# A change to a kernel

A Trainium2 kernel in raw Bass. Each change is traced through the code before it is run; then its result is given, and at the end why.

## The inputs

From the reference program:

~~~python
D_MODEL = 1024
BATCH = 1
SEQ = 256
DEPTH = 1
N_MEM = 256
ATTN_HEADS = 8
ATTN_HEAD_DIM = D_MODEL // 16
DILATED_PATTERNS = ((128, 1), (512, 4), (2048, 16))
RET_HEADS = 4
RET_QK_DIM = D_MODEL // 16
RET_V_DIM = D_MODEL // 8
RET_CHUNK = 128
RET_BASE_EXP = 5
ATTN_WIDTH = ATTN_HEADS * ATTN_HEAD_DIM
RET_QK_WIDTH = RET_HEADS * RET_QK_DIM
RET_V_WIDTH = RET_HEADS * RET_V_DIM
MIX_WIDTH = ATTN_WIDTH + RET_V_WIDTH
IN_PROJ_COLS = 3 * ATTN_WIDTH + 2 * RET_QK_WIDTH + 2 * RET_V_WIDTH
MEM_HEADS = 4
MEM_HEAD_DIM = D_MODEL // MEM_HEADS
N_GROUPS = 4
EXPERTS_PER_GROUP = 8
N_EXPERTS = N_GROUPS * EXPERTS_PER_GROUP
EXPERT_TOP_K = 2
EXPERT_FF = D_MODEL // 2
MOE_BLOCK = 128
NORM_EPS = 1e-6
GN_EPS = 1e-5
NEG_INF = -1e30
DEPTH_2 = 2
HEAD_DIM = 64
BLK = 128
GRID_W = 64
WIN_HEADS = 4
WIN_KV_HEADS = 2
WINDOW = 128
MLA_HEADS = 4
MLA_Q_RANK = 256
MLA_KV_RANK = 128
MLA_NOPE = 64
MLA_ROPE = 32
MLA_V = 64
AX_HEADS = 4
AX_KV_HEADS = 2
DIFF_HEADS = 4
DIFF_QK = 32
def setup_inputs(seed=0):
    out = dict(first_inputs(seed))
    for name, value in second_inputs(seed + 1).items():
        if name != "x":
            out[name + "_2"] = value
    return out
def setup_inputs(seed=0):
    import zlib
    import numpy as np
    out = dict(_drawn_inputs(seed))
    spreads = {}
    factors = {'attn_q_norm_w': 2.729,
     'mem_q_norm_w': 3.449,
     'mem_k_norm_w': 3.367,
     'win_sink_2': 8.0,
     'mla_q_norm_2': 8.0,
     'mla_kv_norm_2': 8.0,
     'ax_q_norm_2': 8.0,
     'ax_k_norm_2': 8.0,
     'diff_subln_2': 8.0}
    for name, (base, spread) in spreads.items():
        noise = np.random.default_rng([zlib.crc32(name.encode()), seed]).standard_normal(out[name].shape)
        drawn = base * np.exp(spread * noise) if base else spread * noise
        out[name] = jnp.asarray(drawn.astype(out[name].dtype))
    for name, factor in factors.items():
        out[name] = (out[name] * factor).astype(out[name].dtype)
    return out
~~~

## The kernel

This version passes the check below. Parts that the changes do not touch are left out, as marked.

~~~python
from contextlib import ExitStack
import numpy as np
import concourse.bass as bass
from concourse import mybir
F32 = mybir.dt.float32
F32R = mybir.dt.float32r
I32 = mybir.dt.int32
ALU = mybir.AluOpType
ACT = mybir.ActivationFunctionType
X = mybir.AxisListType.X
P = 128
S = 256
NT = S // P
D = 1024
# ... lines 15 to 38 left out
B0, C0, A0, D0 = 0, 416, 928, 1440
QW, KVW, ROPE = 256, 128, 32
BH, BQ = 4, 96
N_CONST = 8
# ... lines 43 to 47 left out
TURN = 6 * TEAM
# ... lines 49 to 51 left out
class Steps:
    def __init__(self, eng, sem):
        self.eng, self.sem, self.n, self.base = eng, sem, 0, 0
# ... lines 55 to 66 left out
def build(nc, d_x, d_mem, d_w1, d_we, d_wf, d_w2, d_cT1, d_row1, d_wr, d_cT2, d_row2, d_ln, d_tab, d_bias, d_out):
    ctx = ExitStack()
    with ctx:
        here = [16640]
        def at(name, offset, shape, dt=F32):
            return nc.alloc_sbuf_tensor_at(name, shape, dt, offset=offset)
        def sb(name, shape, dt=F32):
            size = int(np.prod(shape[1:])) * 4
            offset = here[0]
            here[0] += -(-size // 32) * 32
            return at(name, offset, shape, dt)
        ring = sb("ring", [P, SLOTS * CH])
        x = sb("x", [P, NT, D])
        xT_at = here[0]
# ... lines 81 to 86 stand in the diff
        iota = sb("iota", [P, S])
        rel_at = here[0]
        rel = sb("rel", [P, 2, NT, S])
# ... lines 90 to 97 left out
        zeros = sb("zeros", [P, 512], mybir.dt.bfloat16)
        minus_half = sb("minus_half", [P, 8])
        grows = sb("grows", [P, P])
        gcol = sb("gcol", [P, 3 * LAYERS, 2, KD])
        last_turn = sb("last_turn", [P, 1], I32)
        last_pair_at = sb("last_pair_at", [P, 1], I32)
        work = here[0]
        assert work + 59680 + 6144 <= nc.sbuf_usable_end, (work, nc.sbuf_usable_end)
        slot = [ring[:, s * CH:(s + 1) * CH] for s in range(SLOTS)]
# ... lines 107 to 112 stand in the diff
        xTl0 = at("xTl0", work + 45056, [P, KD, S], F32R)
        xTl1 = at("xTl1", work + 24576, [P, KD, S], F32R)
        mTh = at("mTh", 16640 + 10 * 4 * CH, [P, KD, S], F32R)
# ... lines 116 to 118 left out
        high2 = [[at("high2_0", xT_at, [P, CH], F32R)[:], at("high2_1", work + 28672, [P, CH], F32R)[:]],
# ... lines 120 to 153 left out
        hh = [at(f"hh{i}", bias_at + i * 1024, [P, S], F32R) for i in range(2)]
        hl = [at(f"hl{i}", bias_at + 2048 + i * 1024, [P, S], F32R) for i in range(2)]
        sg = at("sg", bias_at + 4096, [P, 2, S])
        hf = at("hf", bias_at + 6144, [P, 2, S])
        ln = at("ln", bias_at + 8192, [P, 2, D])
        proj2 = at("proj2", work, [P, NT, PROJ2])
        qkT2 = at("qkT2", work + 17664, [P, 18, S])
        def block2(n):
            return n + 12 if n < 4 else n - 4 if n < 16 else n
        cT = at("cT", work + 36096, [P, 3, S])
        qm = at("qm", work + 39168, [P, NT, BH, BQ])
        km = at("km", work + 42240, [P, NT, BH, BQ])
        vm = at("vm", work + 45312, [P, NT, BH, 64])
        cat2 = at("cat2", work + 47360, [P, NT, D])
        catTh = at("catTh", bias_at, [P, KD, S], F32R)
# ... lines 169 to 173 left out
        bank = [ctx.enter_context(nc.psum_tensor(f"bank{i}", [P, 512], F32)) for i in range(8)]
        def sem(name):
            return ctx.enter_context(nc.semaphore(name))
        first_in = sem("first_in")
        consts_in = sem("consts_in")
# ... lines 179 to 186 left out
        bias_in = sem("bias_in")
# ... lines 188 to 197 left out
        d_used = sem("d_used")
# ... lines 199 to 271 left out
        xc_ok = sem("xc_ok")
        xf_ok = sem("xf_ok")
        xp_ok = sem("xp_ok")
        xk_ok = sem("xk_ok")
        pre_ok = sem("pre_ok")
        z_ok = sem("z_ok")
        ss, rs = small[:, 0:2], small[:, 4:6]
        rs_sq, rsm = small[:, 2:4], small[:, 6:8]
        ssk = small[:, 236:244].rearrange("p (h t) -> p h t", t=NT)
        rsk = small[:, 244:252].rearrange("p (h t) -> p h t", t=NT)
        ssq = small[:, 8:40].rearrange("p (t h) -> p t h", t=NT)
        rsq = small[:, 40:72].rearrange("p (t h) -> p t h", t=NT)
# ... lines 284 to 292 left out
        nrd = small[:, 164:168].rearrange("p (b t) -> p b t", b=2)
        gs = small[:, 168:232]
        nmean, nmr = small[:, 232:233], small[:, 233:234]
# ... lines 296 to 304 stand in the diff
            return [T[first:first + n, blk, tok(i)] for i in range(NT)], T[first:first + n, blk, :]
        units1 = []
        for h in range(AH):
            rows = 64 * (h % 2)
            q, _ = head_rows(qkT, h // 2, rows, 64)
            _, k = head_rows(qkT, 4 + h // 2, rows, 64)
            c = 2 * AH * AD + h * AD
            units1.append(Unit([q], [k], [proj[:, t, c:c + AD] for t in range(NT)], AD ** -0.5,
                               cat[:, :, h * AD:(h + 1) * AD], bias=bias[:, h]))
        for h in range(MH):
            qs = [head_rows(mqT, 2 * h + b, 0, P)[0] for b in range(2)]
            ks = [head_rows(mkT, 2 * h + b, 0, P)[1] for b in range(2)]
            units1.append(Unit(qs, ks, [mkv[:, h, t] for t in range(NT)], MD ** -0.5,
                               cat[:, :, h * MD:(h + 1) * MD]))
        units2 = []
        for h in range(4):
            at_q, kv = [0, 2, 1, 3][h], h // 2
            q, _ = head_rows(qkT2, block2(at_q // 2), 64 * (at_q % 2), 64)
            _, k = head_rows(qkT2, block2(2), 64 * kv, 64)
            c = A0 + 384 + 64 * kv
            units2.append(Unit([q], [k], [proj2[:, t, c:c + 64] for t in range(NT)], 64 ** -0.5,
# ... lines 326 to 336 stand in the diff
            _, k = head_rows(qkT2, block2(7), 64 * kv, 64)
            c = C0 + 384 + 64 * kv
            units2.append(Unit([q], [k], [proj2[:, t, c:c + 64] for t in range(NT)], 1.0,
                               cat2[:, :, 512 + h * 64:512 + (h + 1) * 64]))
        for h in range(BH):
            q, _ = head_rows(qkT2, block2(10 + h), 0, BQ)
            _, k = head_rows(qkT2, block2(14 + h), 0, BQ)
            units2.append(Unit([q], [k], [vm[:, t, h, :] for t in range(NT)], 1.0,
                               cat2[:, :, 256 + h * 64:256 + (h + 1) * 64]))
        order = [0, 2, 1, 3, *range(4, 12), 12, 14, 13, 15, 16, 17, 18, 19]
        units2 = [units2[n] for n in order]
        for us, banks in ((units1[:AH], [0, 1] * (AH // 2)),
                          (units2, [0, 1] * 7 + [6, 0, 1, 6, 0, 1])):
            seen = {}
            for n, b in enumerate(banks):
                us[n].bank, us[n].after = b, seen.get(b)
                seen[b] = n
# ... lines 354 to 360 stand in the diff
        RING0 = 0
        def tiles_in(s):
            return range(s * CH // FTW, ((s + 1) * CH - 1) // FTW + 1)
# ... lines 364 to 378 left out
        class Run:
            def __init__(self, slots, lands, parts, highs, used, high, low_v, low_p, t, th):
                self.slots, self.lands, self.parts, self.highs = slots, lands, parts, highs
                self.used, self.high, self.low_v, self.low_p, self.t, self.th = used, high, low_v, low_p, t, th
# ... lines 383 to 401 left out
        def high1_of(act, n):
            act.wait_ge(d_land[n % SLOTS1], 16 * LANDS1[n])
            if n >= 2:
                act.wait_ge(d_used, n - 1)
            act.activation(high1[n % 2], slot[n % SLOTS1], ACT.Copy).then_inc(dh_ok, 1)
# ... lines 407 to 414 left out
        def run2(l, r):
            chunks = [range(0, PART2[3]), [PART2[4] + c for c in OUT_ORDER]][r]
            land = [dense_ready(l, c) for c in chunks]
            done = l * (DENSE2 - 1) + DENSE1 + r * PART2[3]
            low_v = l * (DENSE2 - 5) + (LOWV1 + r * (PART2[3] - 2))
            return Run([s for s, _ in land], [v for _, v in land], [[(4, D), (8, D), (9, W3)], [(4, D)]][r], high2[r],
                       l * DENSE2 + (DENSE1 + chunks[0]), done, low_v, l * 4 + (LOWP1 + 2 * r),
                       l * T2 + (T1 + [4, 19][r]), l * 4 + 20)
        def act_high(act, run, c):
            act.wait_ge(d_land[run.slots[c]], run.lands[c])
            if c >= 2:
                act.wait_ge(d_used, run.used + (c - 1))
            else:
                act.wait_ge(d_used, run.used)
            n = run.width(c)
            act.activation(run.highs[c % 2][:, 0:n], slot[run.slots[c]][:, 0:n], ACT.Copy).then_inc(dh_ok, 1)
# ... lines 431 to 441 left out
        def act_high_T(act, run, weights=None):
            for j in range(4):
                act.wait_ge(t_ps, run.t + (j + 1))
                if weights is None:
                    ins = act.activation(xTh[:, 2 * j:2 * j + 2].rearrange("p k s -> p (k s)"), bank[4 + j][:], ACT.Copy)
                else:
                    for b in range(2):
                        k = 2 * j + b
                        ins = act.activation(xTh[:, k], bank[4 + j][:, b * S:(b + 1) * S], ACT.Copy,
                                             scale=weights[:, k:k + 1])
# ... lines 452 to 471 left out
        def inverse_root(pool, dst):
            half = minus_half[:, 0:1]
            for _ in range(len(dst.shape) - 2):
                half = half.unsqueeze(1)
            pool.tensor_tensor(dst, dst, half.to_broadcast(list(dst.shape)), ALU.pow).then_inc(pow_ok, 1)
# ... lines 477 to 488 left out
        def pe_moe(pe, tokens):
# ... lines 490 to 499 left out
            pe.transpose(bank[5][:, 0:rows], grows[0:rows, :], ident[0:rows, 0:rows]).then_inc(gcol_ps, 1)
# ... lines 501 to 521 left out
            def weights_T(it):
                pe.wait_ge(m_oh, it * 2 + 2)
                for i in range(NT):
                    ins = pe.transpose(bank[7][:, tok(i)], ohg[:, i].rearrange("p e s -> p (e s)"), ident[:])
# ... lines 526 to 532 left out
            def turn(prev, t):
                it = t if prev is None else prev * 2 + (t + 2)
# ... lines 535 to 538 left out
                for e, part in TEAM_ORDER:
# ... lines 540 to 563 left out
                    pe.transpose(bank[7][:, 0:P], hmid[:, e % 2], ident[:]).then_inc(m_hp, 1)
# ... lines 565 to 596 left out
        def act_moe(act, st):
# ... lines 598 to 601 left out
            for j in (0, 2):
                act.wait_ge(t_ps, 34 + j + 1)
                for b in range(2):
                    k = 2 * j + b
                    ins = act.activation(xT[:, k], bank[T_MO[j]][:, b * S:(b + 1) * S], ACT.Copy, scale=colw[:, 8, k:k + 1])
                ins.then_inc(xa_ok, 1)
            act.wait_ge(x_ok, 2)
            act.activation(squared[:], x[:, 1], ACT.Square, accum_out=ss[:, 1:2]).then_inc(sumsq, 1)
            act.wait_ge(r_ok, 1)
            act.wait_ge(pow_ok, 14)
            for i in range(NT):
                ins = act.activation(gs[:, 5 * i:5 * i + 5], gs[:, 5 * i:5 * i + 5], ACT.Exp, scale=rs[:, i:i + 1])
            ins.then_inc(r_ex, 1)
            act.wait_ge(gcol_ps, 1)
            act.activation(gcol[:].rearrange("p j a k -> p (j a k)"), bank[5][:, 0:3 * LAYERS * 2 * KD], ACT.Copy).then_inc(gcol_ok, 1)
            def silu(it, e):
                act.wait_ge(e_used, it * 24 + LAST[e, "u"])
                act.activation(hact[:, e % 2], bank[4 + e % 2][:, 0:P], ACT.Silu).then_inc(m_sg, 1)
            def hidden_T(it, e):
                act.wait_ge(m_hp, it * 4 + (e + 1))
                act.activation(hTe[:, e % 2], bank[7][:, 0:P], ACT.Copy).then_inc(m_hT, 1)
            def out(it, e):
                out_rows(act, it, e, (0, 1), lambda o, i: act.activation(o, i, ACT.Copy), m_yA)
            def turn(it):
                act.wait_ge(m_st, it + 1)
                act.wait_ge(m_sc, it + 1)
                act.activation(sT[:], bank[7][:, 0:S], ACT.Copy).then_inc(m_sT, 1)
# ... lines 629 to 769 left out
        def layer_loads(sp, last_pair):
            for p in range(2):
                sp.sem_inc(f_land[p], 16)
            for l in range(LAYERS):
                for f in range(2):
# ... lines 775 to 778 left out
                    for v in range(FSLOTS):
# ... lines 780 to 784 left out
                        else:
                            sp.wait_ge(d_used, l * DENSE2 + (DENSE1 + 1 + max(last_dense[s] for s in chunks_in(v))))
# ... lines 787 to 793 left out
                    if f == 0:
                        for c in range(DENSE2):
# ... lines 796 to 798 left out
                            else:
                                sp.wait_ge(d_used, l * DENSE2 + (DENSE1 + c - SLOTS + 1))
                            sp.dma_start(slot[s], d_w2[l * DENSE2 + c]).then_inc(d_land[s], 16)
        def ffn_high(act, g, t, p, down):
            dst, first = (whd[p], 2 * D) if down else (whu[p], 0)
            act.activation(dst[:], ring[:, bass.ds(ring_tile(t) + first, D if down else 2 * D)], ACT.Copy).then_inc(wh_ok, 1)
# ... lines 805 to 815 left out
        def tile_landed(act, g, half, p):
            act.wait_ge(f_land[p], (half + (g * (FT // 2) + 2)) * 16)
# ... lines 818 to 834 left out
        def pool_affine(pool, st, j, after, step=0):
# ... lines 836 to 1082 left out
        def norm_sums(dve, st, j, scale, waits, banks):
# ... lines 1084 to 1086 left out
            for b in range(4):
# ... lines 1088 to 1090 left out
                st.link(dve.scalar_tensor_tensor(part, part, ALPHA / scale, bank[banks[b]][:], ALU.mult, ALU.add))
                st.then(dve.bn_stats(bn[:, i, c], part))
                if c == 1:
                    st.sync()
                    st.link(dve.bn_aggr(mean[:, i], bn[:, i].rearrange("p c k -> p (c k)")))
                    dve.tensor_scalar(rs[:, i:i + 1], mean[:, i, 1:2], 1.0, EPS2 / scale ** 2, ALU.mult, ALU.add)\
# ... lines 1097 to 1099 left out
        def layer_norm(dve, st, j, scale, waits, banks=range(4)):
            norm_sums(dve, st, j, scale, waits, banks)
# ... lines 1102 to 1106 left out
        def act_norm(act, st, j):
            act.wait_ge(var_ok, j // 3 * VAR2 + VAR1 + (1, 5, 7)[j % 3])
            st.link(act.activation(nmean, mean[:, 0, 0:1], ACT.Copy, scale=-1.0))
            act.wait_ge(pow_ok, norm_pow(j))
            st.link(act.activation(nmr, nmean, ACT.Copy, scale=rs[:, 0:1]))
            act.activation(x[:, 0], x[:, 0], ACT.Identity, bias=nmr, scale=rs[:, 0:1]).then_inc(x0_ok, 1)
        def act_norm_T(act, j, tb, order):
            act.wait_ge(gcol_ok, 1)
            for q in order:
# ... lines 1116 to 1118 left out
                for k in (2 * q, 2 * q + 1):
                    ins = act.activation(xf[:, k], bank[4 + q][:, (k % 2) * S:(k % 2 + 1) * S], ACT.Identity,
                                         bias=gcol[:, j, 1, k:k + 1], scale=gcol[:, j, 0, k:k + 1])
# ... lines 1122 to 1153 left out
        def last_norm(dve, st, j, scale, waits):
            norm_sums(dve, st, j, scale, waits, range(4))
# ... lines 1156 to 1158 left out
            st.sync()
            for i in range(NT):
                dve.wait_ge(pow_ok, norm_pow(j) + i)
# ... lines 1162 to 1168 stand in the diff
            for h in range(2):
                k = 2 * OUT_ORDER[pos] + h
                for i in range(NT):
                    ins = pe.transpose(bank[b][:, h * S + i * P:h * S + (i + 1) * P], cat2[:, i, k * P:(k + 1) * P], ident[:])
# ... lines 1173 to 1186 left out
        def pe_out(pe, run, tb, last):
            for i in range(NT):
                ins = out_products(pe, run, 0, 1, i, range(2))
            ins.then_inc(d_used, 1)
# ... lines 1191 to 1193 left out
            for pos in (1, 2):
# ... lines 1195 to 1199 left out
                ins.then_inc(d_used, 1)
# ... lines 1201 to 1210 left out
            ins.then_inc(d_used, 1)
        def pe_layers(pe, tokens):
            for l in range(LAYERS):
# ... lines 1214 to 1216 left out
                def group(n, b):
                    for h, c in enumerate(QK_COLS[2 * n:2 * n + 2]):
                        for i in range(NT):
                            ins = pe.transpose(bank[b][:, h * S + i * P:h * S + (i + 1) * P], proj2[:, i, c:c + P], ident[:])
                    ins.then_inc(t_ps, 1)
                def latents(blocks, b):
                    for h, c in enumerate(blocks):
                        for i in range(NT):
                            ins = pe.transpose(bank[b][:, h * S + i * P:h * S + (i + 1) * P],
                                               proj2[:, i, CQ + c * P:CQ + (c + 1) * P], ident[:])
                    ins.then_inc(t_ps, 1)
                s, landed = dense_ready(l, PART2[3])
# ... lines 1229 to 1233 left out
                def keys_values(i, b):
                    ins = pe.matmul(bank[b][:], cT[:, 2, tok(i)], slot[s][:, 2 * BH * BQ:2 * BH * BQ + 512],
                                    start=True, stop=True)
                    ins.then_inc((mla_ps, d_used)[i], 1)
                def heads_first():
                    pe.wait_ge(den_a, l * 3 + (DENA1 + 2))
                    pe.wait_ge(den_v, l * 3 + (DENV1 + 2))
                    group(0, 4)
                    group(1, 5)
                def scores_first():
# ... lines 1244 to 1247 left out
                    pe_scores(pe, [units2[v] for v in AHEAD2[0]])
# ... lines 1249 to 1253 left out
                def between(u):
                    if u == 0:
                        group(2, 6)
# ... lines 1257 to 1274 left out
                    if u == 6:
                        pe.wait_ge(kv_ok, l * 2 + 1)
                        pe.wait_ge(rope_ok, l * 2 + 1)
                        group(3, 7)
                    if u == 7:
                        pe.wait_ge(kv_ok, l * 2 + 2)
                        group(4, 6)
                    if u == 8:
                        pe.wait_ge(rope_ok, l * 2 + 2)
                    if 8 <= u < 12:
                        j = u - 8
                        pe.wait_ge(t_out, tb + 10 + j)
                        for b in range(2):
                            for i in range(NT):
                                ins = pe.transpose(bank[7 - j % 2][0:BQ, b * S + i * P:b * S + (i + 1) * P],
                                                   (qm, km)[j % 2][:, i, 2 * (j // 2) + b], ident[:])
# ... lines 1291 to 1298 left out
                        pe_cat_T(pe, 1, 7)
                    if u == 19:
                        pe.wait_ge(o_ok, l * UNITS2 + (UNITS1 + 16))
                        pe.wait_ge(t_out, tb + 17)
                        pe_cat_T(pe, 2, 7)
                def before_scores(u):
                    if u in QK_READY:
                        pe.wait_ge(t_out, tb + QK_READY[u])
                after_first = {u: ahead for u, ahead in AHEAD2.items() if u > 0}
                pe_units(pe, units2, lg2, l * UNITS2 + UNITS1, after_first, old=1, between=between, keep=MIX_KEEP,
                         ready=before_scores, drain=lambda: pe_out_first(pe, run2(l, 1), tb))
                pe_out(pe, run2(l, 1), tb, (l + 1) * UNITS2 + UNITS1)
                pe_ffn(pe, l, 1)
        def act_layers(act, st):
            for l in range(LAYERS):
# ... lines 1314 to 1317 left out
                used = l * DENSE2 + DENSE1
# ... lines 1319 to 1324 left out
                evac_a = [lambda n=n, width=width: evac_act(act, n, l * 4 + (HALF1 + n + 1), proj2[:, 0, n * D:n * D + width], width)
# ... lines 1326 to 1329 left out
                act.dma_start(bias[:].rearrange("p h t s -> p (h t s)"), d_bias[1]).then_inc(bias_in, 16)
# ... lines 1331 to 1334 left out
                act.wait_ge(t_ps, tb + 5)
                act.activation(qkT2[:, block2(0):block2(0) + 2].rearrange("p k s -> p (k s)"), bank[4][:], ACT.Copy).then_inc(ta_out, 1)
                act.wait_ge(lam_in, l + 1)
                act.activation(lam2, lam2, ACT.Exp).then_inc(lam_ex, 1)
                run = run2(l, 1)
                def between(u):
                    if u in (2, 3):
                        i = u - 2
                        act.wait_ge(mla_ps, l * 3 + i + 1)
                        act.activation(qm[:, i].rearrange("p h d -> p (h d)"), bank[7 - i][:, 0:BH * BQ], ACT.Copy)\
                           .then_inc(c_a, 1)
                def head(pos, h):
                    k = 2 * OUT_ORDER[pos] + h
                    act.wait_ge(t_ps, tb + 16 + pos)
                    return act.activation(catTh[:, k], bank[7][:, h * S:(h + 1) * S], ACT.Copy, scale=colw2[:, k:k + 1])
# ... lines 1350 to 1360 left out
                act_units(act, units2, lg2, l * UNITS2 + UNITS1, old=1, between=between, behind=behind)
# ... lines 1362 to 1372 left out
        def dve_layers(dve, st):
            for l in range(LAYERS):
                dve_ffn(dve, st, l, 0)
                tb = l * T2 + (T1 + 4)
                used = l * DENSE2 + DENSE1
# ... lines 1378 to 1385 left out
                def squares():
                    dve.wait_ge(den_a, l * 3 + (DENA1 + 1))
                    dve.wait_ge(den_v, l * 3 + (DENV1 + 1))
                    for i in range(NT):
                        lat, ax = tmp2[:, 0:384], tmp2[:, 384:768]
                        st.then(dve.tensor_tensor(lat, proj2[:, i, CQ:CQ + 384], proj2[:, i, CQ:CQ + 384], ALU.mult))
                        st.link(dve.tensor_tensor(ax, proj2[:, i, C0:C0 + 384], proj2[:, i, C0:C0 + 384], ALU.mult))
# ... lines 1393 to 1400 left out
                def scales():
                    dve.wait_ge(pow_ok, l * POW2 + (POW1 + 3))
                    for i in range(NT):
                        st.then(dve.tensor_scalar(proj2[:, i, CQ:CQ + QW], proj2[:, i, CQ:CQ + QW], rsq[:, i, 0:1], None, ALU.mult))
                        ins = dve.tensor_scalar(proj2[:, i, CQ + QW:CQ + 384], proj2[:, i, CQ + QW:CQ + 384],
# ... lines 1406 to 1410 left out
                    for i in range(NT):
                        ax = proj2[:, i, C0:C0 + 384].rearrange("p (h d) -> p h d", h=6)
                        st.then(dve.tensor_tensor(ax, ax, bc(rsq[:, i, 2:8], 64), ALU.mult))
                    st.sync()
                    for i in range(NT):
                        ins = dve.tensor_tensor(proj2[:, i, C0:C0 + 384], proj2[:, i, C0:C0 + 384], row2[:, 0:384], ALU.mult)
# ... lines 1417 to 1425 left out
                evacs = [lambda n=n, width=width: evac_dve(dve, n, used + PART2[n + 1],
                                                           proj2[:, 1, n * D:n * D + width], width)
                         for n, width in enumerate((D, D, W3))]
                stream(project, run, 2, [evacs[0], evacs[1], lambda: None])
                def group(n, b, inc=1, scale=1.0):
                    dve.wait_ge(t_ps, tb + (n + 5 if n < 3 else n + 7))
                    dve.tensor_scalar(qkT2[:, block2(2 * n):block2(2 * n) + 2].rearrange("p k s -> p (k s)"), bank[b][:], scale, None,
                                      ALU.mult).then_inc(t_out, inc)
# ... lines 1434 to 1437 left out
                def keys_values(i, b):
                    dve.wait_ge(*((mla_ps, l * 3 + 3), (d_used, used + PART2[4]))[i])
                    kv = bank[b][:].rearrange("p (h d) -> p h d", h=BH)
                    st.then(dve.tensor_copy(km[:, i, :, 0:64], kv[:, :, 0:64]))
                    dve.tensor_copy(vm[:, i], kv[:, :, 64:128]).then_inc(kv_ok, 1)
                group(1, 5, 2)
# ... lines 1444 to 1450 stand in the diff
                        dve.wait_ge(lam_ex, l + 1)
                        st.link(dve.tensor_tensor(nlam[:, 0:1], lam2[:, 1:2], lam2[:, 0:1], ALU.subtract))
                        st.link(dve.tensor_tensor(nlam[:, 0:1], nlam[:, 0:1], row2[:, 516:517], ALU.subtract))
# ... lines 1454 to 1457 left out
                    if u == 6:
                        group(3, 7)
                    if u == 7:
                        group(4, 6, scale=64 ** -0.5)
                    if 8 <= u < 12:
                        j = u - 8
                        dve.wait_ge(t_ps, tb + (12 + j))
                        at_b = block2(10 + 4 * (j % 2) + 2 * (j // 2))
                        dve.tensor_scalar(qkT2[0:BQ, at_b:at_b + 2, :],
                                          bank[7 - j % 2][0:BQ].rearrange("p (b s) -> p b s", b=2),
                                          (BQ ** -0.5, 1.0)[j % 2], None, ALU.mult).then_inc(t_out, 1)
                def behind(u):
                    if u == DIFF_DONE + 1:
                        dve.wait_ge(o_ok, l * UNITS2 + (UNITS1 + DIFF_DONE))
                        sq = tmp2[:, 0:512].rearrange("p (t d) -> p t d", t=NT)
                        st.link(dve.tensor_tensor(sq, cat2[:, :, 768:1024], cat2[:, :, 768:1024], ALU.mult))
                        st.link(dve.tensor_reduce(ssq[:, :, 0:4], sq.rearrange("p t (h d) -> p t h d", h=4), X, ALU.add))
                        dve.tensor_scalar(rsq[:, :, 0:4], ssq[:, :, 0:4], 1.0 / 64, EPS2, ALU.mult, ALU.add).then_inc(var_ok, 1)
                    if u == DIFF_DONE + 2:
                        dve.wait_ge(pow_ok, l * POW2 + (POW1 + 4))
                        st.link(dve.tensor_scalar(rsq[:, :, 0:4], rsq[:, :, 0:4], row2[:, 517:518], None, ALU.mult))
                        for i in range(NT):
                            od = cat2[:, i, 768:1024].rearrange("p (h d) -> p h d", h=4)
# ... lines 1481 to 1496 left out
                dve_units(dve, st, units2, lg2, l * UNITS2 + UNITS1, old=1, between=between, behind=behind, after_first=evacs[2])
# ... lines 1498 to 1502 left out
                layer_norm(dve, st, l * 3 + 1, 1.0, [(w_bk, l * 2 + (BK1 + 1)), (half_ok, l * 4 + (HALF1 + 4)), (w_bk, l * 2 + (BK1 + 2)),
                                                     (d_used, used + DENSE2)], BANKS_W)
# ... lines 1505 to 1507 left out
        def pool_layers(pool, st):
# ... lines 1509 to 1521 left out
            for l in range(LAYERS):
# ... lines 1523 to 1538 left out
                for i in range(NT):
                    v = proj2[:, i, C0:C0 + 384].rearrange("p (h a b d) -> p h a b d", h=6, a=2, b=2)
# ... lines 1541 to 1565 left out
                for c in range(2):
# ... lines 1567 to 1569 left out
                    pool.wait_ge(d_used, run.used)
# ... lines 1571 to 1586 left out
        def _(sp):
            def dense_chunk(n):
                s = n % SLOTS1
                if n >= SLOTS1:
                    sp.wait_ge(d_used, n - SLOTS1 + 1)
# ... lines 1592 to 1600 left out
            for i in range(NT):
                sp.dma_start(x[:, i], d_x[i * P:(i + 1) * P, :]).then_inc(x_in[i], 16)
                if i == 0:
                    sp.dma_start(ident[:], d_tab[:, 0:P]).then_inc(first_in, 16)
# ... lines 1605 to 1616 left out
            for dst, src in loads:
                sp.dma_start(dst[:] if not isinstance(dst, bass.AP) else dst, src).then_inc(consts_in, 16)
# ... lines 1619 to 1621 left out
            for n in range(3, DENSE1):
                dense_chunk(n)
                if n == 7:
                    sp.dma_start(bias[:], d_bias[0]).then_inc(bias_in, 16)
            def expert_chunk(pair, j, place):
                e, c = TEAM_CHUNKS[j % TURN]
                src = d_we[((pair % (TEAMS // 2)) * 2 * TEAM + (j // TURN * TEAM + e)) * 6 + c]
                s, _ = expert_place(place)
                sp.dma_start(slot[s], src).then_inc(e_land[s], 16)
            by_slot = {expert_place(j)[0]: j for j in range(ESLOTS + EXTRA)}
            for free in (12, 13, 0, 1, 2, 3, 10, 11, 14, 15, 4, 16, 17, 5, 6, 8, 7, 9, 18, 19, 20):
                if free < SLOTS1:
                    sp.wait_ge(d_used, DENSE1 - SLOTS1 + free + 1)
                elif free < SLOTS1 + 2:
                    sp.wait_ge(d_used, DENSE1 - 1 + free - SLOTS1)
                elif free < SLOTS:
                    sp.wait_ge(d_used, V1[-1] + 1)
# ... lines 1639 to 1644 left out
                elif free == ESLOTS + 2:
                    sp.wait_ge(d_used, DENSE1)
# ... lines 1647 to 1651 left out
            used = 2 * TURN
# ... lines 1653 to 1656 left out
            with sp.Fori(0, last_pair) as prev:
                for j in range(used):
                    sp.wait_ge(e_used, prev * used + (used - ESLOTS + j + 1))
# ... lines 1660 to 1683 left out
        def pe_part(pe, run, part, xh, xl, n, tb=None, banks=None, tops=None, inside=None):
# ... lines 1685 to 1688 left out
            for c in range(first, end):
# ... lines 1690 to 1736 left out
                ins.then_inc(d_used, 1)
# ... lines 1738 to 1743 left out
        def pe_dense1(pe, n0, banks, xl, chunks=range(4), tb=None, staggered=True):
            for c in chunks:
# ... lines 1746 to 1770 left out
                ins.then_inc(d_used, 1)
        def pe_mem(pe, n, b, halves=range(NT)):
# ... lines 1773 to 1779 left out
            if NT - 1 in halves:
                ins.then_inc(d_used, 1)
        def pe_rows_T(pe, src, banks, waits):
            for i in range(NT):
                for b in range(KD):
                    if b % 4 == 0:
                        pe.wait_ge(*waits[2 * i + b // 4])
                    ins = pe.transpose(bank[banks[b // 2]][:, (b % 2) * S + i * P:(b % 2) * S + (i + 1) * P],
                                       src[:, i, b * P:(b + 1) * P], ident[:])
                    if i == NT - 1 and b % 2 == 1:
                        ins.then_inc(t_ps, 1)
        def pe_pair_T(pe, srcs, b):
            for h, src in enumerate(srcs):
                for i in range(NT):
                    ins = pe.transpose(bank[b][:, h * S + i * P:h * S + (i + 1) * P], src[i], ident[:])
            ins.then_inc(t_ps, 1)
        def act_high_pair(act, t, b, dst, j, weights):
            act.wait_ge(t_ps, t)
            for h in range(2):
                k = 2 * j + h
                ins = act.activation(dst[:, k], bank[b][:, h * S:(h + 1) * S], ACT.Copy,
                                     scale=1.0 if weights is None else weights[:, k:k + 1])
            ins.then_inc(th_ok, 1)
        def dve_low_pair(dve, th, b, high, dst, j, weights):
            dve.wait_ge(th_ok, th)
            for h in range(2):
                k = 2 * j + h
                ins = dve.scalar_tensor_tensor(dst[:, k], bank[b][:, h * S:(h + 1) * S],
                                               1.0 if weights is None else weights[:, k:k + 1],
                                               high[:, k].bitcast(F32), ALU.mult, ALU.subtract)
            ins.then_inc(t_out, 1)
        def act_memory(act, n, h, b, key):
            act.wait_ge(d_used, n + 1)
# ... lines 1813 to 1815 left out
            for i in range(NT):
                ins = act.activation(mkv[:, h, i], bank[b][:, i * MD:(i + 1) * MD], ACT.Copy, scale=rsm[:, i:i + 1])
# ... lines 1818 to 1836 left out
        def evac_act(act, n, parts, dst, width=D):
            act.wait_ge(half_ok, parts)
            sel = 4 * (n % 2)
            for c0 in range(0, width, 512):
                c1 = min(c0 + 512, width)
                ins = act.activation(dst[:, c0:c1], bank[sel + c0 // 512][:, 0:c1 - c0], ACT.Copy)
            ins.then_inc(den_a, 1)
        def evac_dve(dve, n, base_used, dst, width=D):
            dve.wait_ge(d_used, base_used)
# ... lines 1846 to 1850 left out
        def dve_T(dve, dst, nblocks, base, weights=None, rows=P):
            for j in range(0, nblocks, 2):
# ... lines 1853 to 1855 left out
                if weights is None:
# ... lines 1857 to 1860 left out
        def pe_keep(pe, b, n):
            for _ in range(n):
                pe.matmul(bank[b][:], zeros[:, 0:P], zeros[:], start=True, stop=True, skip_group_check=True)
        def pe_scores(pe, units):
            for i in range(NT):
# ... lines 1866 to 1872 stand in the diff
            pe_keep(pe, 2 + u % 2, keep)
            pe.wait_ge(ex_ok, n + 1)
            for t in range(NT):
                for i in range(NT):
                    ins = pe.transpose(bank[2 + u % 2][:, t * S + i * P:t * S + (i + 1) * P],
                                       lg[:, u % 2, i, t * P:(t + 1) * P], ident[:])
            ins.then_inc(pt_ps, 1)
        def pe_values(pe, u, n, unit, keep=1):
            pe_keep(pe, 4 + u % 2, keep)
            pe.wait_ge(pt_ok, n + 1)
            for i in range(NT):
                for t in range(NT):
                    ins = pe.matmul(bank[4 + u % 2][:, i * unit.dv:(i + 1) * unit.dv],
                                    pT_at[:, u % 2, t, tok(i)], unit.v[t], start=(t == 0), stop=(t == NT - 1))
            ins.then_inc(pv_ps, 1)
        def pe_units(pe, units, lg, n0, pairs, old=0, between=None, keep=None, ready=None, drain=None):
# ... lines 1889 to 1893 left out
            for u in range(len(units)):
# ... lines 1895 to 1897 left out
                if u in pairs:
                    for v in pairs[u]:
# ... lines 1900 to 1902 left out
                        if after is not None:
                            pe.wait_ge(ex_ok if units[after].bias is None else lg_ok, n0 + after + 1)
# ... lines 1905 to 1915 left out
        def act_units(act, units, lg, n0, old=0, between=None, behind=None):
            for u, unit in enumerate(units):
# ... lines 1918 to 1923 left out
                for i in range(NT):
                    if unit.bias is None:
                        src, dst, scale = bank[unit.bank][:, i * S:(i + 1) * S], lg[:, b, i, 0:S], unit.scale
                    else:
                        w = S + (unit.sink is not None)
                        src = dst = lg[:, b, i, 0:w]
                        scale = 1.0
                    ins = act.activation(dst, src, ACT.Exp, bias=nmax[:, b, i:i + 1], scale=scale,
# ... lines 1932 to 1938 left out
                act.activation(pT_at[:, b].rearrange("p t s -> p (t s)"), bank[2 + b][:], ACT.Copy).then_inc(pt_ok, 1)
                if between:
                    between(u)
        def dve_logits(dve, st, u, n, unit, lg, old):
# ... lines 1943 to 1947 left out
            src = bank[unit.bank][:].rearrange("p (i s) -> p i s", i=NT)
            if unit.bias is None:
                dve.tensor_reduce(nmax[:, b], src, X, ALU.max, negate=True).then_inc(lg_ok, 1)
                return
            w = S + (unit.sink is not None)
            st.then(dve.scalar_tensor_tensor(lg[:, b, :, 0:S], src, unit.scale, unit.bias, ALU.mult, ALU.add))
            if unit.sink is not None:
                st.then(dve.tensor_copy(lg[:, b, :, S:w], unit.sink.unsqueeze(1).to_broadcast([P, NT, 1])))
            st.sync()
            dve.tensor_reduce(nmax[:, b], lg[:, b, :, 0:w], X, ALU.max, negate=True).then_inc(lg_ok, 1)
        def dve_output(dve, st, u, n, unit):
# ... lines 1959 to 2013 left out
        def _(pool):
# ... lines 2015 to 2046 left out
        def _(pe):
# ... lines 2048 to 2090 left out
            pe.wait_ge(consts_in, 16 * N_CONST)
# ... lines 2092 to 2173 left out
        def _(act):
# ... lines 2175 to 2251 left out
            for h in range(2):
                act.wait_ge(*((w_bk, 3), (half_ok, 5))[h])
                act.activation(mq[:, 0, h * 512:(h + 1) * 512], bank[BANKS_MQ[h]][:], ACT.Copy).then_inc(mq_bk, 1)
# ... lines 2255 to 2262 left out
            def exponentials(u):
# ... lines 2264 to 2267 left out
                for i in range(NT):
                    ins = act.activation(lg1[:, b, i, 0:S], bank[b][:, i * S:(i + 1) * S], ACT.Exp, bias=nmax[:, b, i:i + 1],
                                         scale=rsq[:, i, u:u + 1], accum_out=den[:, b, i:i + 1])
                ins.then_inc(ex_ok, 1)
            def probs(u):
# ... lines 2273 to 2275 left out
                act.activation(pT_at[:, b].rearrange("p t s -> p (t s)"), bank[2 + b][:], ACT.Copy).then_inc(pt_ok, 1)
# ... lines 2277 to 2290 left out
        def _(dve):
# ... lines 2292 to 2294 left out
            def projected(n):
                dve.wait_ge(d_used, 4 * n + 4)
# ... lines 2297 to 2329 left out
            dve.wait_ge(consts_in, 16 * N_CONST)
# ... lines 2331 to 2386 left out
            dve.wait_ge(bias_in, 16)
# ... lines 2388 to 2402 left out
            def residual(k, n, banks, at_bk):
                for i in range(NT):
                    for h in range(2):
                        dve.wait_ge(*((w_bk, at_bk + 1), (half_ok, (4, 6)[k]), (w_bk, at_bk + 2), (d_used, n + 1))[2 * i + h])
# ... lines 2407 to 2430 left out
            for h in range(2):
                dve.wait_ge(*((w_bk, 4), (d_used, MQ1 + 4))[h])
# ... lines 2433 to 2490 left out
def lay_out(a):
# ... lines 2492 to 2541 left out
    for l in range(LAYERS):
        sub = np.concatenate([a["diff_subln_2"][l]] * 2)[:, None]
        cT2.append(np.concatenate([np.tile(one, (1, 6)), np.tile(sub, (1, 2)), col(a["mla_q_norm_2"][l]),
                                   col(a["mla_kv_norm_2"][l])], 1))
        init = 0.8 - 0.6 * np.exp(-0.3 * l)
        row2.append(np.tile(np.concatenate([np.tile(a["ax_q_norm_2"][l], 4), np.tile(a["ax_k_norm_2"][l], 2),
# ... lines 2548 to 2585 left out
~~~

## The check

Each version is built for the chip and then run in the instruction-level simulator with its race detector on. The run must end, and the outputs must be finite and agree with the reference within bounds. A version can fail by a data race, a semaphore race, a deadlock, NaN or inf, wrong values, a read of memory that it has not written, or a refusal by the build. The simulator fills memory that was never written with NaN and refuses most reads of bytes that still belong to an earlier tile.

## Change 1, to the kernel above

~~~diff
--- before.py
+++ after.py
@@ -81,6 +81,7 @@
         xT = sb("xT", [P, KD, S])
         bias_at = here[0]
         bias = sb("bias", [P, 8, NT, S])
+        ident_at = here[0]
         ident = sb("ident", [P, P])
         before = sb("before", [P, P])
         ones = sb("ones", [P, P])
@@ -107,6 +108,8 @@
         slot += [at(f"more{i}", offset, [P, CH])[:]
                  for i, offset in enumerate((bias_at, bias_at + 4 * CH, work + 32768, work + 32768 + 4 * CH,
                                              work + 49152, work + 49152 + 4 * CH, work + 24576, work, xT_at))]
+        ident_r = at("ident_r", ident_at, [P, P], F32R)
+        bias_r = at("bias_r", bias_at, [P, 8, NT, S], F32R)
         ring_r = at("ring_r", 16640, [P, SLOTS * CH], F32R)
         slot_r = [ring_r[:, s * CH:(s + 1) * CH] for s in range(SLOTS)]
         xTh = at("xTh", xT_at, [P, KD, S], F32R)
@@ -296,9 +299,9 @@
         def tok(i):
             return slice(i * P, (i + 1) * P)
         class Unit:
-            def __init__(self, q, k, v, scale, out, bias=None, sink=None, half=None):
+            def __init__(self, q, k, v, scale, out, bias=None, sink=None, half=None, added=None):
                 self.q, self.k, self.v, self.scale, self.out = q, k, v, scale, out
-                self.bias, self.sink, self.half = bias, sink, half
+                self.bias, self.sink, self.half, self.added = bias, sink, half, added
                 self.dv = v[0].shape[-1]
                 self.bank, self.after = 0, None
         def head_rows(T, blk, first, n):
@@ -326,11 +329,11 @@
                                cat2[:, :, h * 64:(h + 1) * 64], bias=bias[:, h], sink=row2[:, 384 + h:385 + h]))
         for n in range(8):
             h, m = n // 2, n % 2
-            q, _ = head_rows(qkT2, block2(3 + 2 * (n // 4)), 32 * (n % 4), 32)
-            _, k = head_rows(qkT2, block2(4 + 2 * (n // 4)), 32 * (n % 4), 32)
+            q, _ = head_rows(qkT2, block2(4 + n // 4), 32 * (n % 4), 32)
+            _, k = head_rows(qkT2, block2((3, 6)[n // 4]), 32 * (n % 4), 32)
             c = D0 + 512 + 64 * h
-            units2.append(Unit([q], [k], [proj2[:, t, c:c + 64] for t in range(NT)], 32 ** -0.5,
-                               cat2[:, :, 768 + h * 64:768 + (h + 1) * 64], bias=bias[:, 4 + h], half=m))
+            units2.append(Unit([q], [k], [proj2[:, t, c:c + 64] for t in range(NT)], 1.0,
+                               cat2[:, :, 768 + h * 64:768 + (h + 1) * 64], half=m, added=bias_r[:, 4 + h]))
         for h in range(4):
             at_q, kv = [0, 2, 1, 3][h], h // 2
             q, _ = head_rows(qkT2, block2(8 + at_q // 2), 64 * (at_q % 2), 64)
@@ -354,7 +357,7 @@
         for n in range(MH):
             units1[AH + n].bank = n % 2
         AHEAD1 = {0: (0, 1), **{u: (u + 1,) for u in range(1, AH - 1)}}
-        AHEAD2 = {0: (0, 1), 1: (2, 3), 3: (4, 5), 5: (6, 7), 7: (8, 9), 9: (10, 11), 11: (12, 13), 13: (14, 15), 15: (16,),
+        AHEAD2 = {0: (0, 1), 1: (2, 3), **{u: (u + 1,) for u in range(3, 11)}, 11: (12, 13), 13: (14, 15), 15: (16,),
                   16: (17,), 17: (18,), 18: (19,)}
         DIFF_DONE = order.index(11) + 1
         PART2 = [0, 4, 8, 9, 10, 14]
@@ -1162,7 +1165,7 @@
                 dve.scalar_tensor_tensor(x[:, i], x[:, i], rs[:, i:i + 1], ln[:, 1], ALU.mult, ALU.add)\
                    .then_inc((x0_ok, x_ok)[i], 1)
         CQ = B0
-        QK_COLS = [A0, A0 + P, A0 + 2 * P, D0, D0 + 2 * P, D0 + P, D0 + 3 * P, C0 + 2 * P, C0, C0 + P]
+        QK_COLS = [A0, A0 + P, A0 + 2 * P, D0 + 2 * P, D0, D0 + P, D0 + 3 * P, C0 + 2 * P, C0, C0 + P]
         QK_READY = {4: 7, 8: 10, 12: 11, 14: 15, 16: 15}
         MIX_KEEP = [(0, 6)] + [(0, 0)] * 19
         def pe_cat_T(pe, pos, b):
@@ -1444,7 +1447,7 @@
                 dve.wait_ge(bias_in, l * 16 + 32)
                 def between(u):
                     if u == 0:
-                        group(2, 6)
+                        group(2, 6, scale=32 ** -0.5)
                         latents(0, 2, 7, tb + 8)
                     if u == 1:
                         latents(2, 1, 6, tb + 9)
@@ -1866,7 +1869,10 @@
                 for unit in units:
                     for b in range(len(unit.q)):
                         ins = pe.matmul(bank[unit.bank][:, i * S:(i + 1) * S], unit.q[b][i], unit.k[b],
-                                        start=(b == 0), stop=(b == len(unit.q) - 1))
+                                        start=(b == 0), stop=(b == len(unit.q) - 1 and unit.added is None))
+                    if unit.added is not None:
+                        ins = pe.matmul(bank[unit.bank][:, i * S:(i + 1) * S], ident_r[:], unit.added[:, i],
+                                        start=False, stop=True)
                     if i == NT - 1:
                         ins.then_inc(sc_ps, 1)
         def pe_probs_T(pe, u, n, lg, keep=1):
~~~

### Trace

1. The hunks, in order.
- Hunk 1 records `ident_at`, with no change of size.
- Hunk 2 adds the F32R views `ident_r` at `ident_at` and `bias_r` at `bias_at`.
- Hunk 3 gives `Unit` a field `added`.
- Hunk 4 changes the eight differential units: q from blocks 4 and 5, k from blocks 3 and 6, scale 1.0, no `bias`, and `added=bias_r[:, 4 + h]`.
- Hunk 5 makes `AHEAD2` one unit ahead for u = 3 to 10 (banks 0 and 1).
- Hunk 6 swaps `QK_COLS[3]` and `QK_COLS[4]`.
- Hunk 7 scales `group(2, 6)` by 32 ** -0.5.
- Hunk 8 ends each `added` group with a matmul of `ident_r` against the bias.

2. Space and extent. Both views lie over existing tensors and `here[0]` does not move. `bias_r` has the shape of `bias`, 8 x 2 x 256 x 4 = 16384 bytes per partition, and `ident_r` covers 512 bytes, as `ident` does. Nothing is out of bounds.

3. Do the columns still reach the right heads? `group(n)` transposes `QK_COLS[2n:2n+2]`. Group 1 now takes A0+2P and D0+2P, group 2 takes D0 and D0+P, and group 3 takes D0+3P and C0+2P. Blocks 4 and 5 are therefore the two q halves, and blocks 3 and 6 the two k halves. Unit n = 0 reads q at `block2(4)` = 0 and k at `block2(3)` = 15. Unit 3 reads the same blocks at row 96. Unit 4 reads q at block 5 (place 1) and k at `block2(6)` = 2. Unit 7 does the same at row 96. The q and k start rows match, and the pairing is the old one.

4. Is the scale applied once? Group 2 writes `block2(4):block2(4) + 2`, places 0 and 1, which hold only differential q, times 32 ** -0.5. Group 1 (windowed k and differential k) and group 3 stay unscaled. `Unit.scale` is 1.0, so the score is q k / sqrt(32), with the bias added unscaled. That matches the old `scalar_tensor_tensor`.

5. Are the blocks ready? `QK_READY` gives 4:7 and 8:10. `t_out` stands at tb+4 after the run's transposes, `group(1, 5, 2)` brings it to tb+6, and group 2 to tb+7. Latents bring tb+8 and tb+9, and group 3 brings tb+10. Position 4 needs blocks 3 and 4, both present at tb+7. Position 8 needs blocks 5 and 6, present at tb+10. The waits fit the new layout.

6. Does TensorE read `bias_r` before the second table lands? Previously only VectorE read it, behind `dve.wait_ge(bias_in, l * 16 + 32)`. No such wait is added on TensorE. That VectorE wait stands before `between`, and `group(2, 6)` is issued inside `between(0)`. Its increment is the one that makes `t_out` tb+7. TensorE's first differential score is position 4, behind `pe.wait_ge(t_out, tb + QK_READY[u])`, that is tb+7. The chain is DMA, `bias_in`, VectorE group 2, `t_out`, TensorE. It is ordered.

7. Can the bias bytes be overwritten too early? `catTh` is 8 x 256 x 4 = 8192 bytes at `bias_at`, which covers heads 0 to 3 only. `ln` at `bias_at + 8192` covers heads 4 to 7, and its load is left out. The new read of a unit ends before `sc_ps`, so it ends before VectorE's `lg_ok` for that unit. Any release tied to the old reader's completion therefore also covers the new one.

8. Who writes `ident_r`? `ident` is loaded by `sp.dma_start(ident[:], d_tab[:, 0:P])` with `first_in`, and TensorE uses `ident[:]` for many transposes before layer 2. The bytes are written. Both new operands lie in SBUF and the output is F32 in PSUM. The printed activation writers of F32R views, such as `xTh` and `catTh`, give F32R outputs, whereas these two views hold bytes written as F32. Whether the builder demands a producer that writes F32R is not settled by the printed lines, and the Trainium skill does not say. It remains a risk.

9. The product. With stationary [P, P] identity and moving [P, 256] `added[:, i]`, the output row m is bias row m of tile i, in the same `i * S` columns. The identity is exact in any rounding, and zero times a finite mask value stays zero. A mask of about -1e30 survives rounding. A non-mask bias could lose low bits. The contents of `d_bias[1]` are left out.

10. Accumulation bits. For i = 0 the q k matmul has start True and stop False, and the identity matmul has start False and stop True. Only then comes i = 1 with start True. The Trainium skill's PSUM page says the first matmul clears the bits of the whole bank and quadrants, not the data. The i = 0 group is complete by then, so its sum is safe. When two units are interleaved they lie in different banks. `ins` is the identity matmul when `sc_ps` is incremented, and the tensor engine page says matmuls complete in program order. A K = 32 matmul followed by a full-array one into the same bank is a new neighbour. The PSUM page's warning concerns different row tiles of one tiling mode, and a K = 128 operand uses all four row groups, so it is not another 32-row tile of that mode.

11. The softmax path. With `unit.bias is None`, VectorE reduces the bank to `nmax` with `negate=True` and increments `lg_ok`. ScalarE then reads `bank[unit.bank]` with scale 1.0 and writes `lg`. Overwriting `lg[:, b]` of u-2 comes after the `pT_at` copy of u-2 on the same ScalarE queue. That copy reads the PSUM transposes of that `lg`, which the left-out `pt_ps` wait should guard.

12. Bank reuse. ScalarE now reads the bank, so the release must be `ex_ok`. The line `pe.wait_ge(ex_ok if units[after].bias is None else lg_ok, n0 + after + 1)` switches by itself. Position 4 at u = 3 follows 2 and uses `lg_ok` n0+3. Position 5 at u = 4 follows 3 and uses `lg_ok` n0+4. Position 6 at u = 5 follows 4 and uses `ex_ok` n0+5. Position 11 at u = 10 follows 9 and uses `ex_ok` n0+10. No bank is overwritten while it is read.

13. Deadlock at u = 11? `11: (12, 13)` makes position 13 wait for `ex_ok` n0+12, the exponential of position 11. Its scores were issued at u = 10. Before the change this spot already needed `lg_ok` n0+12, so VectorE's part is as before. ScalarE first finishes position 10, whose transposes were issued at u = 10. The wait therefore closes without later TensorE work, as far as printed. `pe_probs_T` of position 11 waits for the same count. Positions 4 to 11 each appear once, and 12 onward are unchanged.

14. Weighing. Layout, scale, PSUM group and releases agree. The riskiest new access is TensorE's read of `bias_r`, closed by the `bias_in` wait ahead of group 2 together with `QK_READY[4] = 7`. What remains is a possible build rule on F32R producers and some rounding of the bias. The forecast is a pass.

Verdict before the run: it passes the check (chance of passing: 70 in 100).

### Result

The version read memory that it had not written, or went out of bounds.

~~~text
RuntimeError: Attempt to read data for sbuf tensor ident_r_81 (id: 38) accessed memory that's potentially conflicting with
  - ident_53 (line 72, 
~~~

## Trying a fix

The message, which is cut after "line 72,", says that a read through `ident_r_81` touched memory still held by `ident_53`. `ident` and `ident_r` are two allocations at `ident_at`. The load `sp.dma_start(ident[:], d_tab[:, 0:P])` writes through `ident`, and no printed line writes through `ident_r`, so the new matmul with `ident_r[:]` reads bytes that belong to another tensor. Hunk 2's view sets this off; step 8 counted the bytes as written and missed their owner. `bias_r` repeats the slip, since both table loads write `bias[:]`. A repair must read both operands through the tensors that the loads wrote. Dropping the views does that, keeps the addition on TensorE, and also avoids presenting F32 bytes as F32R, which step 8 left open.

~~~diff
--- before.py
+++ after.py
@@ -82,5 +82,4 @@
         bias_at = here[0]
         bias = sb("bias", [P, 8, NT, S])
-        ident_at = here[0]
         ident = sb("ident", [P, P])
         before = sb("before", [P, P])
@@ -109,6 +108,4 @@
                  for i, offset in enumerate((bias_at, bias_at + 4 * CH, work + 32768, work + 32768 + 4 * CH,
                                              work + 49152, work + 49152 + 4 * CH, work + 24576, work, xT_at))]
-        ident_r = at("ident_r", ident_at, [P, P], F32R)
-        bias_r = at("bias_r", bias_at, [P, 8, NT, S], F32R)
         ring_r = at("ring_r", 16640, [P, SLOTS * CH], F32R)
         slot_r = [ring_r[:, s * CH:(s + 1) * CH] for s in range(SLOTS)]
@@ -334,5 +331,5 @@
             c = D0 + 512 + 64 * h
             units2.append(Unit([q], [k], [proj2[:, t, c:c + 64] for t in range(NT)], 1.0,
-                               cat2[:, :, 768 + h * 64:768 + (h + 1) * 64], half=m, added=bias_r[:, 4 + h]))
+                               cat2[:, :, 768 + h * 64:768 + (h + 1) * 64], half=m, added=bias[:, 4 + h]))
         for h in range(4):
             at_q, kv = [0, 2, 1, 3][h], h // 2
@@ -1872,5 +1869,5 @@
                                         start=(b == 0), stop=(b == len(unit.q) - 1 and unit.added is None))
                     if unit.added is not None:
-                        ins = pe.matmul(bank[unit.bank][:, i * S:(i + 1) * S], ident_r[:], unit.added[:, i],
+                        ins = pe.matmul(bank[unit.bank][:, i * S:(i + 1) * S], ident[:], unit.added[:, i],
                                         start=False, stop=True)
                     if i == NT - 1:
~~~

Both operands now belong to the tensors that their loads wrote, so neither read meets a foreign owner. They are F32, like q and k, so the group has one dtype and the bias needs no F32R rounding. No space or count changes. What the first refusal may have hidden is the load of `ln` over heads 4 to 7, whose waits are left out, and the 32-row product followed by a full-array one in one bank. A pass is likelier than not. Chance of passing: 73 in 100.

The patched version passed the check.

The pass confirms that reading `ident[:]` and `bias[:, 4 + h]` directly removes the refusal, though the patched version was not run on a chip. It cures the checker's ownership fault and adds no wait; the addresses read are the same, and only the dtype of the two operands differs. It gives up the two F32R operands, while the addition stays on TensorE. The pass does not prove any single hunk alone. The forecast's worry over the `ln` load rested on left-out lines. The message names only `ident_r`, so that `bias_r` would be refused as well is inferred. The word "must" was too strong: separate F32R tensors, written under their own names, would also give the operands an owner, and no run tests that.

## Why change 1 failed

The stated check refuses "most reads of bytes that still belong to an earlier tile", and here ownership goes by tensor, not by address alone. Before the change, the printed identity transposes read `ident[:]` and VectorE took the bias from `bias[:, 4 + h]`, the tensors that the loads wrote.

A chip would not be harmed by the naming. The Trainium skill's SBUF page describes an operand as one start address with steps and counts, and the bytes were there. What F32R does to unrounded F32 bits was not run.

The trace in hindsight. Step 8 stopped too early at "The bytes are written.", which holds for the addresses: it left out the name. It noticed that `xTh` and `catTh` have writers under their own F32R names while the two new views do not, but treated this only as a possible builder rule about dtype. Step 6 made the same omission for `bias_r`: it proved order through the `bias_in` chain, not ownership. Step 2 passed both overlays on size alone. Step 14 went wrong in its list of what remains: it names a possible build rule and rounding, and leaves out ownership of the bytes.

Step 10 closed the 32-row matmul followed by a full-array one in one bank by a narrow reading of the PSUM page's warning. The patched version keeps that pair and passes the check, which is not a run on a chip. The F32R doubts of steps 8 and 9 are absent there, since both new operands are F32. The deciding recounts of steps 3, 5 and 12 stand.

To carry over. When a change allocates a second tensor over bytes already in use and reads through it, find the instruction that writes those bytes under that new name before the first read; under this checker, for most reads, a correct address, extent and semaphore chain do not replace it. A second dtype alone is not a second tensor: the kernel's `high[:, k].bitcast(F32)` is a view of `high` itself, not a new allocation.
